# A change to a kernel

A Trainium2 kernel in Tile. Each change is traced through the code before it is run; then its result is given, and at the end why.

## The inputs

From the reference program:

~~~python
D_MODEL = 1024
BATCH = 1
SEQ = 512
DEPTH = 1
GRID_W = 64
CTX_LEN = 256
D_HYENA = 512
HYENA_ORDER = 2
FILTER_EMB = 33
FILTER_WIDTH = 64
FILTER_TARGET = 1e-2
FAST_DECAY_PCT = 0.3
SLOW_DECAY_PCT = 1.5
N_HEADS = 4
HEAD_DIM = 64
D_ATTN = N_HEADS * 2 * HEAD_DIM
ROPE_BASE = 10000.0
Q_BLOCK = 128
D_FF = ((8 * D_MODEL + 3 * 256 - 1) // (3 * 256)) * 256
EPS = 1e-6
OFF_Q = (HYENA_ORDER + 1) * D_HYENA
OFF_K = OFF_Q + D_ATTN
OFF_V = OFF_K + D_ATTN
OFF_G = OFF_V + D_ATTN
N_COLS = OFF_G + 2 * D_MODEL
DEPTH_2 = 2
N_MIXERS = 2
CHUNK = 128
GMLP_WIDTH = 2 * D_MODEL
GMLP_GROUPS = 8
GMLP_GROUP_DIM = GMLP_WIDTH // GMLP_GROUPS
FOX_HEAD_DIM = 64
FOX_HEADS = D_MODEL // FOX_HEAD_DIM
FOX_WIDTH = FOX_HEADS * FOX_HEAD_DIM
D_FF_2 = 4 * D_MODEL
N_GMLP = (DEPTH_2 + 1) // 2
N_FOX = DEPTH_2 // 2
RMS_EPS = 1e-6
LN_EPS = 1e-5
_drawn_inputs = setup_inputs
def setup_inputs(seed=0):
    out = dict(first_inputs(seed))
    for name, value in second_inputs(seed + 1).items():
        if name != "x":
            out[name + "_2"] = value
    return out
def setup_inputs(seed=0):
    import zlib
    import numpy as np
    out = dict(_drawn_inputs(seed))
    spreads = {}
    factors = {'g_mix_post': 2.955,
     'g_ffn_post': 3.081,
     'hy_conv_b': 8.0,
     'hy_f_b1': 3.416,
     'hy_f_b2': 2.826,
     'hy_f_freq': 8.0,
     'lambda_q1': 8.0,
     'lambda_k1': 8.0,
     'lambda_q2': 3.493,
     'att_subln_g': 4.174,
     'gmlp_ln_g_2': 7.426,
     'gmlp_ln_b_2': 7.322,
     'fox_q_g_2': 8.0,
     'fox_k_g_2': 8.0,
     'mix_norm_g_2': 3.221}
    for name, (base, spread) in spreads.items():
        noise = np.random.default_rng([zlib.crc32(name.encode()), seed]).standard_normal(out[name].shape)
        drawn = base * np.exp(spread * noise) if base else spread * noise
        out[name] = __import__('jax').numpy.asarray(drawn.astype(out[name].dtype))
    for name, factor in factors.items():
        out[name] = (out[name] * factor).astype(out[name].dtype)
    return out
~~~

## The kernel

This version passes the check below. Parts that the changes do not touch are left out, as marked.

~~~python
import math
from contextlib import ExitStack
import numpy as np
import concourse.bass as bass
import concourse.tile as tile
from concourse import mybir
F32 = mybir.dt.float32
F32R = mybir.dt.float32r
I32 = mybir.dt.int32
AF = mybir.ActivationFunctionType
ALU = mybir.AluOpType
AX = mybir.AxisListType
P = 128
T = 512
D = 1024
KD = D // P
LC = 256
NH = 4
FF = 2816
NFT = FF // P
FF2 = 4096
E2 = 2048
FH = 16
RT2 = math.sqrt(0.5)
V_BADA, V_GMIXPRE, V_GMIXPOST, V_GFFNPRE, V_GFFNPOST = 0, 48, 56, 64, 72
V_MIX2, V_MLP2 = 80, 96
V_CW, V_CB = 112, 148
V_SUBLN, V_LNG, V_LNB, V_QG, V_KG = 160, 161, 177, 193, 194
V_N = 195
def host_consts():
# ... lines 31 to 60 left out
    L = T
# ... lines 62 to 67 left out
    zc = z[idx].T
    deltas = np.abs(np.linspace(math.log(1e-2) / 1.5, math.log(1e-2) / 0.3, 512, dtype=f4))
    dec = np.exp((-t[:, None] * deltas[None, :]).astype(f4).astype(np.float64))
    decc = dec[idx]
    decc[L] = 0.0
    decc = decc.reshape(4, 2, P, 512).transpose(0, 2, 1, 3).reshape(4, P, 1024)
    half = 16
    inv = (f4(10000.0) ** (-np.arange(half, dtype=f4) / f4(half))).astype(f4)
    pos = np.arange(T)
    d = np.arange(P) % 64
# ... lines 78 to 88 left out
    return {
        "dft": dft.astype(f4), "zc": zc.astype(f4), "decay": decc.astype(f4), "rope": rope.astype(f4),
        "sel": sel.astype(f4),
        "bones": bones.astype(f4), "ident": np.eye(P, dtype=f4),
    }
def host_layout(inp):
    g = {k: np.asarray(v) for k, v in inp.items()}
    o = {}
    def col(v):
        return np.asarray(v).reshape(-1, P).T
    def wa(w):
        k, n = w.shape
        return w.reshape(k // P, P, n // P, P).transpose(2, 1, 0, 3).reshape(n // P, P, k)
    def wb(w):
        k, n = w.shape
        return w.reshape(k // 256, 2, P, n // 512, 512).transpose(3, 0, 2, 1, 4).reshape(n // 512, k // 256, P, 1024)
    def pair(a):
        n, _, k = a.shape
        return a.reshape(n // 2, 2, P, k).transpose(0, 2, 1, 3).reshape(n // 2, P, 2 * k)
    o["x"] = g["x"][0].reshape(4, P, D)
    o["ctx"] = g["ctx"][0].reshape(2, P, D)
    o["cc"] = np.stack([g["c"][0], g["c_ctx"]]).reshape(2, KD, P).transpose(2, 1, 0).reshape(P, 2 * KD)
    o["c_row"] = np.stack([g["c"][0], g["c_ctx"]])
# ... lines 112 to 155 left out
        o[f"w_m1_{i}"] = wa(g["mlp_w1_2"][i])
        o[f"w_m2_{i}"] = wa(g["mlp_w2_2"][i])
    o.update(host_consts())
    return {k: np.ascontiguousarray(v) for k, v in o.items()}
class VTile:
    def __init__(self, pool, shape, dtype, name):
        self.pool, self.shape, self.dtype, self.name = pool, tuple(shape), dtype, name
        self.writers, self.readers = [], []
        self.fin = 0.0
        self.real = None
class View:
    __slots__ = ("t", "ops", "part", "free")
    def __init__(self, t, ops=(), part=None, free=None):
        self.t, self.ops = t, ops
        self.part = part if part is not None else np.arange(t.shape[0])
        self.free = free if free is not None else np.arange(int(np.prod(t.shape[1:]))).reshape(t.shape[1:])
    @property
    def shape(self):
        return (len(self.part),) + self.free.shape
    def _with(self, op, part, free):
        return View(self.t, self.ops + (op,), part, free)
    def __getitem__(self, idx):
        i = idx if isinstance(idx, tuple) else (idx,)
        return self._with(("get", idx), self.part[i[0]], self.free[i[1:]] if i[1:] else self.free)
    def bitcast(self, dt):
        return self._with(("bitcast", dt), self.part, self.free)
    def unsqueeze(self, ax):
        return self._with(("unsqueeze", ax), self.part, np.expand_dims(self.free, ax - 1))
    def to_broadcast(self, shape):
        return self._with(("to_broadcast", shape), self.part, np.broadcast_to(self.free, tuple(shape[1:])))
    def rearrange(self, pat, **sizes):
        lhs, rhs = [x.split("(") for x in pat.split("->")]
        names = lhs[1].split(")")[0].split()
        head = lhs[0].split()
        assert len(head) == 1 and rhs[0].split()[0] == head[0]
        n = self.free.shape[0]
        known = int(np.prod([sizes[a] for a in names if a in sizes]))
        dims = [sizes[a] if a in sizes else n // known for a in names]
        out = rhs[0].split()[1:]
        return self._with(("rearrange", pat, sizes), self.part, self.free.reshape(dims).transpose([names.index(a) for a in out]))
    def resolve(self):
        ap = self.t.real
        for op in self.ops:
            if op[0] == "get":
                ap = ap[op[1]]
            elif op[0] == "rearrange":
                ap = ap.rearrange(op[1], **op[2])
            else:
                ap = getattr(ap, op[0])(op[1])
        return ap
    def region(self):
        if self.t.pool in PSUM_POOLS:
            return (0, P, int(self.free.min()) // T, int(self.free.max()) // T + 1)
        return (int(self.part[0]), int(self.part[-1]) + 1, int(self.free.min()), int(self.free.max()) + 1)
PSUM_POOLS = ("ps",)
def overlap(a, b):
    return a is None or b is None or (a[0] < b[1] and b[0] < a[1] and a[2] < b[3] and b[2] < a[3])
class Op:
    __slots__ = ("i", "eng", "call", "args", "kw", "preds", "succs", "cost", "allocs", "gate", "table", "start", "end", "npred", "ready", "lead", "bytes")
ACT_TABLE = {"Exp": "e", "Tanh": "e", "Ln": "l", "Silu": "s", "Sin": "s", "Gelu_apprx_tanh": "u"}
DMA_ENG = {"sync": "SP", "gpsimd": "POOL", "scalar": "ACT"}
class Recorder:
    def __init__(self):
        self.ops = []
        self.gate, self.lead = [], 8000.0
        for e in ("tensor", "vector", "scalar", "gpsimd", "sync"):
            setattr(self, e, RecEngine(self, e))
    def add(self, eng, call, args, kw):
        op = Op()
        op.i, op.call, op.args, op.kw = len(self.ops), call, args, kw
        op.eng = eng
        op.gate, op.lead, op.allocs = list(self.gate), self.lead, []
        outs, ins = [], []
        vs = [a for a in args if isinstance(a, View)]
        if "out" in kw:
            outs.append(kw["out"])
            ins += vs
        elif vs and vs[0] is args[0]:
            outs.append(vs[0])
            ins += vs[1:]
        else:
            ins += vs
        if call == "tensor_tensor_reduce":
            outs.append(ins.pop())
        if kw.get("accum_out") is not None:
            outs.append(kw["accum_out"])
        ins += [v for k, v in kw.items() if k not in ("out", "accum_out") and isinstance(v, View)]
        preds = set()
        for v in ins:
            t, r = v.t, v.region()
            preds.update(o for o, q in t.writers if overlap(q, r))
            assert t.writers, (t.name, call)
        for v in outs:
            t, r = v.t, v.region()
            preds.update(o for o, q in t.writers if overlap(q, r))
            preds.update(o for o, q in t.readers if overlap(q, r))
        for v in ins:
            v.t.readers.append((op.i, v.region()))
        for v in outs:
            t, r = v.t, v.region()
            if not t.writers:
                op.allocs.append(t)
            if r is not None:
                inside = lambda q: q is not None and r[0] <= q[0] and q[1] <= r[1] and r[2] <= q[2] and q[3] <= r[3]
                t.writers = [w for w in t.writers if not inside(w[1])]
                t.readers = [w for w in t.readers if not inside(w[1]) or w[0] == op.i]
            t.writers.append((op.i, r))
        preds.discard(op.i)
        op.preds = preds
        self.cost(op, outs, ins)
        self.ops.append(op)
        return op
    def cost(self, op, outs, ins):
        n = max([int(np.prod(v.shape[1:])) for v in ins] + [int(np.prod(v.shape[1:])) for v in outs])
        psum = any(v.t.pool in PSUM_POOLS for v in ins + outs)
        op.table, op.bytes = None, 0
        c = op.call
        if c == "dma_start":
            v = (outs + ins)[0]
            op.bytes = 4 * int(np.prod(v.shape))
            op.cost = 60.0 if op.eng == "SP" else 1000.0
        elif op.eng == "PE":
            n = int(np.prod(outs[0].shape[1:]))
            if c == "transpose":
                op.cost = 107.0
            else:
                wide = any(v.t.dtype == F32 and not any(o[0] == "bitcast" for o in v.ops) for v in ins)
                op.cost = max(107.0, n * (1.67 if wide else 0.4215))
        elif op.eng == "DVE":
            fast = c in ("tensor_copy", "tensor_scalar", "memset") and not psum
            op.cost = n * (0.521 if fast else 1.042) + 65.0
        elif op.eng == "ACT":
            op.cost = n * 0.833 + 93.0 + (93.0 if op.kw.get("accum_out") is not None else 0.0)
            extra = [a for a in op.args[2:] if isinstance(a, View)] + [v for k, v in op.kw.items() if k in ("scale", "bias") and isinstance(v, View)]
            op.cost += 93.0 * bool(extra) + 50.0 * (len(extra) > 1)
            f = op.args[2] if c == "activation" else None
            op.table = ACT_TABLE.get(f.name) if f is not None else None
        else:
            op.cost = (n * 165.0 + 300.0) if op.kw.get("op") == ALU.pow else n * 2.2 + 100.0
    def schedule(self, caps, ahead=4000, backlog=8000.0):
        import heapq
        ops = self.ops
        for o in ops:
            o.succs, o.npred, o.ready, o.start, o.end = [], len(o.preds), 0.0, None, None
        uses, span = {}, {}
        for o in ops:
            for v in self.views(o):
                span[v.t] = (span.get(v.t, (o.i,))[0], o.i)
        load = {p: np.zeros(len(ops) + 1, np.int32) for p in caps}
        for t, (a, b) in span.items():
            if t.pool in caps:
                load[t.pool][a:b + 1] += 1
        for p in caps:
            assert load[p].max() <= caps[p], (p, load[p].max(), caps[p], ops[int(load[p].argmax())].i)
        for o in ops:
            for p in o.preds:
                ops[p].succs.append(o.i)
            for t in {v.t for v in self.views(o)}:
                uses[t] = uses.get(t, 0) + 1
        free = dict(caps)
        engs = ("SP", "PE", "ACT", "DVE", "POOL")
        avail = {e: [] for e in engs}
        ready = {e: [] for e in engs}
        busy = {e: 0.0 for e in engs}
        table = None
        bw = 0.0
        events = []
        head = 0
        def push(o):
            heapq.heappush(avail[o.eng], (o.ready, o.i))
        for o in ops:
            if not o.npred:
                push(o)
        now = 0.0
        heapq.heappush(events, (0.0, 0, None))
        done = 0
        while done < len(ops):
            if not events:
                left = [o for o in ops if o.start is None][:5]
                raise RuntimeError(f"stuck at {now}: {[(o.i, o.eng, o.call, [t.name for t in o.allocs]) for o in left]} {free}")
            now = events[0][0]
            while events and events[0][0] <= now:
                _, _, ev = heapq.heappop(events)
                if ev is not None:
                    free[ev] += 1
            progress = True
            while progress:
                progress = False
                while head < len(ops) and ops[head].start is not None:
                    head += 1
                for e in engs:
                    if busy[e] > now:
                        continue
                    while avail[e] and avail[e][0][0] <= now:
                        heapq.heappush(ready[e], heapq.heappop(avail[e])[1])
                    pick, skipped, alt = None, [], None
                    while ready[e]:
                        i = heapq.heappop(ready[e])
                        o = ops[i]
                        if i - head > ahead:
                            skipped.append(i)
                            break
                        ok = True
                        need = {}
                        for t in o.allocs:
                            if t.pool in caps:
                                need[t.pool] = need.get(t.pool, 0) + 1
                        for p, k in need.items():
                            if free[p] < k or (i > head and load[p][head:i].max() + k > caps[p]):
                                ok = False
                        if ok and o.gate:
                            for g in o.gate:
                                if ops[g].start is None or ops[g].end > now + o.lead:
                                    ok = False
                                    if ops[g].start is not None:
                                        heapq.heappush(events, (ops[g].end - o.lead, -1, None))
                                    break
                        if ok and o.call == "dma_start" and bw > now + backlog:
                            ok = False
                            heapq.heappush(events, (bw - backlog, -1, None))
                        if ok and e == "ACT" and o.table and table and o.table != table and alt is None:
                            alt = i
                            continue
                        if ok and alt is not None and i - alt > 300:
                            skipped.append(i)
                            break
# ... lines 382 to 384 left out
                        skipped.append(i)
                        if len(skipped) > 60:
                            break
                    if pick is None and alt is not None:
                        pick, alt = alt, None
                    if alt is not None:
                        skipped.append(alt)
                    for s in skipped:
                        heapq.heappush(ready[e], s)
                    if pick is None:
                        if avail[e]:
                            heapq.heappush(events, (avail[e][0][0], -1, None))
                        continue
                    o = ops[pick]
                    progress = True
                    cost = o.cost
                    if e == "ACT" and o.table and o.table != table:
                        cost += 1283.0
                        table = o.table
                    o.start = now
                    busy[e] = now + cost
                    if o.call == "dma_start":
                        bw = max(bw, now + cost) + o.bytes / 330.0
                        o.end = bw + 2000.0
                    else:
                        o.end = now + cost
                    done += 1
                    heapq.heappush(events, (busy[e], -1, None))
                    for t in o.allocs:
                        if t.pool in caps:
                            free[t.pool] -= 1
                            load[t.pool][head:o.i] += 1
                    for t in {v.t for v in self.views(o)}:
                        uses[t] -= 1
                        t.fin = max(t.fin, o.end)
                        if not uses[t] and t.pool in caps:
                            load[t.pool][head:span[t][1] + 1] -= 1
                            heapq.heappush(events, (t.fin + 100.0, o.i, t.pool))
                    for s in o.succs:
                        q = ops[s]
                        lat = 0.0 if q.eng == o.eng == "PE" else (60.0 if q.eng == o.eng else 200.0)
                        q.ready = max(q.ready, o.end + lat)
                        q.npred -= 1
                        if not q.npred:
                            push(q)
                            heapq.heappush(events, (max(q.ready, now), -1, None))
        self.total = max(o.end for o in ops)
        return sorted(ops, key=lambda o: (o.start, o.i))
    @staticmethod
    def views(o):
        return [v for v in list(o.args) + list(o.kw.values()) if isinstance(v, View)]
    def issue(self, nc, order, pools):
        names = {"PE": nc.tensor, "DVE": nc.vector, "ACT": nc.scalar, "POOL": nc.gpsimd, "SP": nc.sync}
        for o in order:
            for v in self.views(o):
                t = v.t
                if t.real is None:
                    t.real = pools[t.pool](t)
            args = [a.resolve() if isinstance(a, View) else a for a in o.args]
            kw = {k: a.resolve() if isinstance(a, View) else a for k, a in o.kw.items()}
            getattr(names[o.eng], o.call)(*args, **kw)
class RecEngine:
    ENG = {"tensor": "PE", "vector": "DVE", "scalar": "ACT", "gpsimd": "POOL", "sync": "SP"}
    def __init__(self, rec, name):
        self._rec, self._eng = rec, self.ENG[name]
    def __getattr__(self, call):
        return lambda *a, **k: self._rec.add(self._eng, call, a, k)
class Builder:
    def __init__(self, ctx, tc, A, out, dbg=None):
        self.ctx, self.tc, self.A, self.out, self.dbg = ctx, tc, A, out, dbg or {}
        self.nc = tc.nc
        self.uid = 0
        self.bg = []
        self.ada_i, self.ada_on = 0, False
    def pump(self, n=1):
        for _ in range(n):
            if self.bg:
                self.bg.pop(0)()
                if self.ada_on and self.ada_i < 24:
                    self.ada_step()
    def nm(self, s):
        self.uid += 1
        return f"{s}_{self.uid}"
    def a(self, dt=F32, n=T):
        return View(VTile("a", [P, T], dt, self.nm("a")))
    def t(self, dt=F32):
        return View(VTile("t", [P, T], dt, self.nm("t")))
    def s(self, n, dt=F32):
        return View(VTile("s", [P, 32], dt, self.nm("s")))[:, :n]
    def w(self, pool, dt, name):
        return View(VTile(pool, [P, 1024], dt, name))
    def ps(self):
        return View(VTile("ps", [P, T], F32, self.nm("ps")))
    def dump(self, name, aps):
        if name in self.dbg:
            for dst, src in zip(self.dbg[name], aps):
                self.nc.gpsimd.dma_start(dst, src)
    def wload(self, src, after=()):
        nc = self.nc
        nc.gate = [w[0] for v in after for w in v.t.writers]
        n = src.shape[-1]
        raw = self.w("wr", F32, self.nm("wr"))
        hi = self.w("wh", F32R, self.nm("wh"))
        lo = self.w("wl", F32R, self.nm("wl"))
        nc.sync.dma_start(raw[:, :n], src)
        nc.gate = []
        nc.scalar.copy(hi[:, :n], raw[:, :n])
        nc.vector.tensor_tensor(lo[:, :n], raw[:, :n], hi[:, :n].bitcast(F32), op=ALU.subtract)
        return hi, lo
    def wkeep(self, src, after=()):
        nc = self.nc
        nc.gate = [w[0] for v in after for w in v.t.writers]
        raw = self.w("wr", F32, self.nm("wr"))
        nc.sync.dma_start(raw[:], src)
        nc.gate = []
        return [self.split(raw[:, e * T:(e + 1) * T]) for e in range(2)]
    def split(self, src, n=T, pool=None):
        nc = self.nc
        hi, lo = self.a(F32R), self.a(F32R)
        nc.scalar.copy(hi[:, :n], src)
        nc.vector.tensor_tensor(lo[:, :n], src, hi[:, :n].bitcast(F32), op=ALU.subtract)
        return hi, lo
# ... lines 507 to 519 left out
    def dup(self, x):
        out = []
        for i in range(2):
            d = self.a(F32R)
            for j in range(2):
                self.nc.gpsimd.dma_start(d[64 * j:64 * j + 64], x[64 * i:64 * i + 64])
            out.append(d)
        return out
    def mm3(self, ps, w, x, start, stop):
        mm = self.nc.tensor.matmul
        mm(ps, w[0], x[0], start=start, stop=False)
        mm(ps, w[0], x[1], start=False, stop=False)
        mm(ps, w[1], x[0], start=False, stop=stop)
    def lin(self, chunks, X, evac, extra=None):
        kt = sum(c[1] for c in chunks)
        ps = self.ps()
# ... lines 536 to 545 left out
    def tok_rms(self, xs, r):
        nc = self.nc
        m = self.s(3)
        for e in range(2):
            junk = self.t()
            nc.scalar.activation(junk[:], xs[e], AF.Square, scale=1.0 / 32, accum_out=m[:, e:e + 1])
        nc.vector.scalar_tensor_tensor(m[:, 2:3], m[:, 0:1], 1e-6, m[:, 1:2], op0=ALU.add, op1=ALU.add)
        nc.gpsimd.tensor_tensor(r, m[:, 2:3], self.mhalf[:, :1], op=ALU.pow)
    def to_feat(self, ys):
        out = []
        for e in range(2):
            ps = self.ps()
            for k in range(4):
                self.nc.tensor.transpose(ps[:, k * P:(k + 1) * P], ys[e][:, k * P:(k + 1) * P], self.ident[:])
                out.append(ps[:, k * P:(k + 1) * P])
        return out
    def tok_scaled(self, xs, r):
        ys = []
        for e in range(2):
            y = self.t()
            self.nc.vector.tensor_scalar(y[:], xs[e], r, None, op0=ALU.mult)
            ys.append(y)
        return ys
    def modulated(self, fs, G, sh, dst):
        nc = self.nc
        for k, f in enumerate(fs):
            if k % 4 == 0:
                tk = self.t()
            t = tk[:, (k % 4) * P:(k % 4 + 1) * P]
            if k % 2:
                nc.scalar.activation(t, f, AF.Identity, scale=G[:, k:k + 1], bias=sh[:, k:k + 1])
            else:
                nc.vector.tensor_scalar(t, f, G[:, k:k + 1], sh[:, k:k + 1], op0=ALU.mult, op1=ALU.add)
            nc.scalar.copy(dst[k][0], t)
            nc.vector.tensor_tensor(dst[k][1], t, dst[k][0].bitcast(F32), op=ALU.subtract)
    def load_tok(self, src, n=4):
        out = []
        for c in range(n):
            xc = [self.a(), self.a()]
            for e in range(2):
                self.nc.sync.dma_start(xc[e][:], src[c][:, e * T:(e + 1) * T])
            out.append(xc)
        return out
    def spill_tok(self, xt):
        out = []
        for xc in xt:
            d = View(VTile("dram", [P, D], F32, self.nm("xd")))
            for e in range(2):
                self.nc.gpsimd.dma_start(d[:, e * T:(e + 1) * T], xc[e][:])
            out.append(d[:])
        return out
# ... lines 597 to 612 left out
    def rsqrt(self, v, n, div, eps, r=None):
        nc = self.nc
        m = self.s(n)
        nc.vector.tensor_scalar(m, v, 1.0 / div, eps, op0=ALU.mult, op1=ALU.add)
        if r is None:
            r = self.s(n)
        nc.gpsimd.tensor_tensor(r, m, self.mhalf[:, :n], op=ALU.pow)
        return r
    def bcast(self, r, nch):
        R = self.ps()
        for c in range(nch):
            self.nc.tensor.transpose(R[:, c * P:(c + 1) * P], r[:, c:c + 1].to_broadcast([P, P]), self.ident[:])
        return R
    CAPS = {"a": 64, "t": 7, "s": 24, "wr": 4, "wh": 3, "wl": 3, "cb": 2, "ps": 8}
    def build(self):
        tc, A = self.tc, self.A
        self.nc = nc = Recorder()
        def const(shape, name, dt=F32):
            return View(VTile("const", shape, dt, name))
        self.const = const
        self.ident = const([P, P], "ident")
# ... lines 634 to 647 left out
        for k in range(KD):
            nc.sync.dma_start(self.out[k * P:(k + 1) * P, :], self.x[k][:])
        order = nc.schedule(self.CAPS)
        print("model", nc.total)
        ctx = self.ctx
        psum = bass.MemoryType.PSUM
        pools = {}
        def pool(key, space=None):
            kw = {"space": space} if space is not None else {}
            p = ctx.enter_context(tc.tile_pool(name=key, bufs=self.CAPS.get(key, 1), **kw))
            tag = {"tag": key} if key in self.CAPS else {}
            pools[key] = lambda t: p.tile(list(t.shape), t.dtype, **(tag or {"tag": t.name}), name=t.name)
        for key in ("const", "a", "t", "s", "wr", "wh", "wl", "cb"):
            pool(key)
        pool("dram", bass.MemoryType.DRAM)
        pool("ps", psum)
        ctx.enter_context(tc.manual_schedule())
        nc.issue(tc.nc, order, pools)
    def silu_c(self):
        nc, A = self.nc, self.A
        self.cc = self.const([P, 2 * KD], "cc")
        nc.gpsimd.dma_start(self.cc[:], A["cc"])
        self.scc = self.const([P, 2 * KD], "scc")
        nc.scalar.activation(self.scc[:], self.cc[:], AF.Silu)
        self.cb = self.c_bcast(0)
    def c_bcast(self, s):
        cb = View(VTile("cb", [P, 1024], F32, f"cb{s}"))
        self.nc.sync.dma_start(cb[:], self.A["c_row"][s:s + 1].to_broadcast([P, 1024]))
        self.nc.scalar.activation(cb[:], cb[:], AF.Silu)
        return cb
    def row_dot(self, raw, cb, out, dst):
        self.nc.vector.tensor_tensor_reduce(out, raw[:], cb[:], 1.0, 0.0, ALU.mult, ALU.add, dst)
# ... lines 680 to 709 left out
    def shift(self, j, cb, o):
        init = self.vec[:, V_BADA + j:V_BADA + j + 1]
        for e in range(2):
            junk = self.t()
            dst = self.m1[:, o + j:o + j + 1]
            self.nc.vector.tensor_tensor_reduce(junk[:], self.ada_s[j][e][:], cb[:, e * T:(e + 1) * T], 1.0, init, ALU.mult, ALU.add, dst)
            init = dst
# ... lines 717 to 741 left out
    def sin(self, ps, b, f, dsts):
# ... lines 743 to 752 left out
        top = math.pi * (1 - 2e-7)
        nc.vector.tensor_scalar(a[:], a[:], top, -top, op0=ALU.min, op1=ALU.max)
        for j, d in enumerate(dsts):
            nc.scalar.activation(d, a[64 * j:64 * j + 64], AF.Sin)
# ... lines 757 to 769 left out
        ps = self.ps()
# ... lines 771 to 773 left out
        ps = self.ps()
# ... lines 775 to 780 left out
    def dmats(self, j, n, after):
        pr = self.wkeep(self.A["dft"][j], after)
        return [tuple(q[:, (i % 4) * P:(i % 4 + 1) * P] for q in pr[i // 4]) for i in range(n)]
# ... lines 784 to 786 left out
        nc.gate = self.late if n else []
# ... lines 788 to 802 left out
        nc.gate = []
# ... lines 804 to 850 left out
        def two(f, g):
            a, b = self.t(), self.t()
            f(a[:])
            g(b[:])
            return prep(a), prep(b)
# ... lines 856 to 864 left out
    def dft2(self, m0, x0, m1, x1):
        ps = self.ps()
        self.mm3(ps[:], m0, (x0[0][:], x0[1][:]), True, False)
        self.mm3(ps[:], m1, (x1[0][:], x1[1][:]), False, True)
        return ps
    def dft_fwd(self, i, d, a, b):
        if i == 0:
            return self.dft2(d[0], a, d[1], b), self.dft2(d[2], a, d[3], b)
        return self.dft2(d[0], a, d[1], b), self.dft2(d[0], b, d[2], a)
    def dload(self, src):
        t = self.a()
        self.nc.gpsimd.dma_start(t[:], src)
        return t
    def conv(self, u, gate, n):
        nc = self.nc
        tt, stt = nc.vector.tensor_tensor, nc.vector.scalar_tensor_tensor
        inv = []
        def sb(ps):
            t = self.a()
            nc.scalar.copy(t[:], ps[:])
            return t
# ... lines 886 to 931 left out
    def block1_mix(self):
# ... lines 933 to 938 left out
        def rows(src, n, o):
            xt = self.load_tok(src, n)
            for c, xc in enumerate(xt):
                r = rx[:, o + c:o + c + 1]
                self.tok_rms([x[:] for x in xc], r)
                for x in xc:
                    nc.vector.tensor_scalar(x[:], x[:], r, None, op0=ALU.mult)
            return xt
# ... lines 947 to 970 left out
        H = list(operands(xt, self.m1[:, 16:24], self.m1[:, 0:8]))
        HC = []
        def ctx_operands():
            ct = rows(A["ctx"], 2, 4)
            cbc = self.c_bcast(1)
            for j in range(KD):
                self.shift(j, cbc, 8)
            HC.extend(operands(ct, self.m1[:, 24:32], self.m1[:, 8:16]))
# ... lines 979 to 982 left out
        def roped(ps):
            r, u = self.a(), self.t()
            nc.vector.stream_shuffle(u[:], ps[:], swap)
            tt(r[:], ps[:], rope[0][:], op=ALU.mult)
            tt(u[:], u[:], rope[1][:], op=ALU.mult)
            tt(r[:], r[:], u[:], op=ALU.add)
            return r
        Qs, Ks, Vs = {}, {}, {}
        def with_ctx(w, h, evac):
            pc = self.ps()
            def ext(k, hi, lo):
                self.mm3(pc[:, :LC], (hi, lo), HC[k], k == 0, k == KD - 1)
            self.lin([(w[h], KD)], H, lambda ps: evac(ps, pc), ext)
        def proj_q(h):
            def ev(ps):
                Qs[h] = self.stack_q(roped(ps))
            self.lin([(A["w_q"][h], KD)], H, ev)
        def proj_k(h):
            def ev(ps, pc):
                hi, lo = self.split(roped(ps)[:])
                c = self.a(F32R)
                nc.scalar.copy(c[:, :LC], pc[:, :LC])
                tt(c[:, LC:], pc[:, :LC], c[:, :LC].bitcast(F32), op=ALU.subtract)
                k1, k2, kc = self.dup(hi), self.dup(lo), self.dup(c)
                Ks[h] = [((k1[i][:], k2[i][:]), (kc[i][:, :LC], kc[i][:, LC:])) for i in range(2)]
            with_ctx(A["w_k"], h, ev)
        def proj_v(h):
            def ev(ps, pc):
# ... lines 1011 to 1018 left out
                V = self.split(pt[:])
# ... lines 1020 to 1027 left out
            def evac(ps):
                u = self.t()
                w = [vec[:, V_CW + 12 * i + j:V_CW + 12 * i + j + 1] for i in range(3)]
                nc.scalar.activation(u[:], ps[:], AF.Identity, bias=vec[:, V_CB + j:V_CB + j + 1], scale=w[1])
                stt(u[:, 1:T], ps[:, 0:T - 1], w[0], u[:, 1:T], op0=ALU.mult, op1=ALU.add)
                stt(u[:, 0:T - 1], ps[:, 1:T], w[2], u[:, 0:T - 1], op0=ALU.mult, op1=ALU.add)
                pt = self.ps()
                for c in range(4):
                    nc.tensor.transpose(pt[:, c * P:(c + 1) * P], u[:, c * P:(c + 1) * P], self.ident[:])
                ut = self.t()
                nc.scalar.copy(ut[:], pt[:])
                nc.gpsimd.dma_start(ud[j // 4][:].rearrange("q (c f) -> q c f", c=4)[:, :, (j % 4) * P:(j % 4 + 1) * P], ut[:].rearrange("q (c f) -> q c f", c=4))
# ... lines 1040 to 1057 left out
        O = self.att_norm(osb)
        Y = [None] * KD
        def att_up(pj):
            hi, lo = self.wload(A["w_attup"][pj], O[0][:1])
            for e in range(2):
                ps = self.ps()
                for k in range(4):
                    sl = slice((e * 4 + k) * P, (e * 4 + k + 1) * P)
                    self.mm3(ps[:], (hi[:, sl], lo[:, sl]), (O[k][0][:], O[k][1][:]), k == 0, k == 3)
                Y[2 * pj + e] = self.a()
                nc.scalar.mul(Y[2 * pj + e][:], ps[:], 0.5)
        def gate_att(j):
            def ev(ps):
                t = self.t()
                nc.scalar.activation(t[:], ps[:], AF.Tanh, scale=0.5)
                stt(Y[j][:], t[:], 1.0, Y[j][:], op0=ALU.add, op1=ALU.mult)
            self.lin([(A["w_g"][8 + j], KD)], H, ev)
        G = [None] * KD
        def gate_hy(j):
            def ev(ps):
                G[j] = self.a()
                nc.scalar.activation(G[j][:], ps[:], AF.Tanh, scale=0.5)
            self.lin([(A["w_g"][j], KD)], H, ev)
# ... lines 1081 to 1089 left out
        Z = []
# ... lines 1091 to 1110 left out
    def post(self, w, X, g, src, tail):
# ... lines 1112 to 1115 left out
        GP = []
# ... lines 1117 to 1122 left out
        def prods(k, c, W):
            xh, xl = X[k][0][:, c * P:(c + 1) * P], X[k][1][:, c * P:(c + 1) * P]
            for e in range(2):
                o = acc[c][e][:]
                mm(o, xh, W[e][0], start=k == 0, stop=False)
                mm(o, xh, W[e][1], start=False, stop=False)
                mm(o, xl, W[e][0], start=False, stop=k == nk - 1)
        for k in range(nk - tail):
            hi, lo = self.wload(w[k], X[k][:1])
            W = [(hi[:, e * T:(e + 1) * T], lo[:, e * T:(e + 1) * T]) for e in range(2)]
# ... lines 1133 to 1147 left out
    def spill_x(self):
        xd = [View(VTile("dram", [P, T], F32, self.nm("xd"))) for k in range(KD)]
        for k in range(KD):
            self.nc.gpsimd.dma_start(xd[k][:], self.x[k][:])
        return xd
    def load_x(self, src):
        self.x = [self.a() for _ in range(KD)]
        for k in range(KD):
            self.nc.gpsimd.dma_start(self.x[k][:], src[k])
    def diff_attention(self, Qs, Ks, Vs):
        nc, A = self.nc, self.A
        tt, stt = nc.vector.tensor_tensor, nc.vector.scalar_tensor_tensor
        NK = T + LC
# ... lines 1161 to 1171 left out
        for h in range(NH):
            Qst, Kst = Qs[h], Ks[h]
            Ax, Ac = [], []
            for c in range(4):
# ... lines 1176 to 1178 left out
                for i in range(2):
                    S = self.ps()
# ... lines 1181 to 1216 left out
    def att_norm(self, osb):
# ... lines 1218 to 1228 left out
        O = []
        for h in range(NH):
            R = self.bcast(r[:, 4 * h:4 * h + 4], 4)
# ... lines 1232 to 1235 left out
    def ffn(self, x1):
        nc, A = self.nc, self.A
        tt = nc.vector.tensor_tensor
        H = [(self.a(F32R), self.a(F32R)) for _ in range(KD)]
# ... lines 1240 to 1242 left out
        W = []
# ... lines 1244 to 1260 left out
        def evg(ps):
            t = self.t()
            nc.scalar.activation(t[:], ps[:], AF.Silu)
            keep["g"] = t
        def evu(ps):
            g = keep["g"]
            tt(g[:], ps[:], g[:], op=ALU.mult)
            hid.append(self.split(g[:]))
        ps = [self.ps() for _ in W]
# ... lines 1270 to 1284 left out
    def scaled(self, g0):
        nc = self.nc
        out = []
        for k in range(KD):
            t = self.t()
            nc.vector.tensor_scalar(t[:], self.x[k][:], self.vec[:, g0 + k:g0 + k + 1], None, op0=ALU.mult)
            out.append(self.split(t[:]))
        return out
    def norm2(self, g0):
        X = self.scaled(g0)
        r, R = self.rms_stats([x[:] for x in self.x])
        Rs = self.a()
        self.nc.scalar.copy(Rs[:], R[:])
        return X, r, Rs
    def lin_b(self, w, ng, X, evac, W):
        mm = self.nc.tensor.matmul
        def prods(ps, c, kp, hl):
            for j in range(2):
                k = 2 * kp + j
                xh, xl = X[k][0][:, c * P:(c + 1) * P], X[k][1][:, c * P:(c + 1) * P]
                mm(ps[:], xh, hl[j][0], start=k == 0, stop=False)
                mm(ps[:], xh, hl[j][1], start=False, stop=False)
                mm(ps[:], xl, hl[j][0], start=False, stop=k == KD - 1)
        def load(g, kp):
            hi, lo = self.wload(w[g, kp], X[2 * kp][:1])
            return [(hi[:, j * T:(j + 1) * T], lo[:, j * T:(j + 1) * T]) for j in range(2)]
# ... lines 1311 to 1323 left out
    def gmlp(self, x2):
        nc, A = self.nc, self.A
        tt, stt = nc.vector.tensor_tensor, nc.vector.scalar_tensor_tensor
        X = [(self.a(F32R), self.a(F32R)) for _ in range(KD)]
# ... lines 1328 to 1354 left out
        def evv(g, c, ps):
            t = self.a()
            nc.scalar.activation(t[:], ps[:], AF.Gelu_apprx_tanh, scale=r[:, c:c + 1])
            v[c][g] = t
        self.lin_b(A["w_gv"], 4, X, evv, Wv)
        Rp = self.bcast(r, 4)
        R = self.a()
# ... lines 1362 to 1381 left out
        def lin_u(j):
            def ev(ps):
                t = self.t()
                tt(t[:], ps[:], R[:], op=ALU.mult)
                nc.scalar.activation(t[:], t[:], AF.Gelu_apprx_tanh)
                us[j] = t
            self.lin([(A["w_gu"][j], KD)], X, ev)
# ... lines 1389 to 1401 left out
        for half in range(2):
            U = []
# ... lines 1404 to 1410 left out
                def evo(ps, j=j):
                    tt(self.x[j][:], self.x[j][:], ps[:], op=ALU.add)
# ... lines 1413 to 1422 left out
                def ev1(ps):
                    t, s = self.t(), self.t()
                    stt(t[:], ps[:], 0.0, R[:], op0=ALU.max, op1=ALU.mult)
                    nc.scalar.activation(s[:], t[:], AF.Square)
                    hid.append(self.split(s[:]))
                self.lin([(w1[ch * 16 + j], KD)], X, ev1)
            for j in range(KD):
                def ev2(ps, j=j):
                    tt(self.x[j][:], self.x[j][:], ps[:], op=ALU.add)
                self.lin([(w2[j][:, (2 * ch + e) * 1024:(2 * ch + e + 1) * 1024], 8) for e in range(2)], hid, ev2)
        self.dump(f"x{4 + 2 * i}", [x[:] for x in self.x])
    def fox(self):
# ... lines 1435 to 1449 left out
        ps = self.ps()
# ... lines 1451 to 1479 left out
        def proj_qk(nm_, w, g0, o, j):
            def ev(ps):
                t = self.a()
                tt(t[:], ps[:], R[:], op=ALU.mult)
# ... lines 1484 to 1498 left out
        def proj_v(j):
            def ev(ps):
                v = self.t()
                tt(v[:], ps[:], R[:], op=ALU.mult)
                pt = self.ps()
                for c_ in range(4):
                    nc.tensor.transpose(pt[:, c_ * P:(c_ + 1) * P], v[:, c_ * P:(c_ + 1) * P], self.ident[:])
                Vs[j] = self.split(pt[:])
            self.lin([(A["w_xv"][j], KD)], X, ev)
        def gate(j):
            def ev(ps):
                t = self.t()
                tt(t[:], ps[:], R[:], op=ALU.mult)
                gs[j] = self.a()
                nc.scalar.activation(gs[j][:], t[:], AF.Tanh, scale=0.5)
            self.lin([(A["w_xg"][j], KD)], X, ev)
        def projs(j):
            return [lambda: proj_qk("q", "w_xq", V_QG, 0, j), lambda: proj_qk("k", "w_xk", V_KG, 64, j), lambda: proj_v(j)]
        for f in projs(0):
            f()
        O = []
        for j in range(KD):
# ... lines 1521 to 1524 left out
            V = Vs[j]
# ... lines 1526 to 1528 left out
            for i in range(2):
# ... lines 1530 to 1539 left out
                for c_ in range(4):
                    n = (c_ + 1) * P
                    S = self.ps()
# ... lines 1543 to 1545 left out
                    L = self.a()
# ... lines 1547 to 1576 left out
            def evo(ps, j=j):
                tt(self.x[j][:], self.x[j][:], ps[:], op=ALU.add)
            self.lin([(A["w_xo"][j], KD)], G, evo)
        self.dump("x5", [x[:] for x in self.x])
def emit(tc, A, out, dbg=None):
    with ExitStack() as ctx:
        Builder(ctx, tc, A, out, dbg).build()
def kernel(**inputs):
# ... lines 1585 to 1589 left out
    for name, a in arrs.items():
        arrays[f"in_{name}_dram"] = a
        A[name] = nc.dram_tensor(f"in_{name}_dram", a.shape, mybir.dt.from_np(a.dtype), kind="ExternalInput").ap()
    out = nc.dram_tensor("out_0_dram", (D, T), F32, kind="ExternalOutput").ap()
# ... lines 1594 to 1599 left out
~~~

## The check

Each version is built for the chip and then run in the instruction-level simulator with its race detector on. The run must end, and the outputs must be finite and agree with the reference within bounds. A version can fail by a data race, a semaphore race, a deadlock, NaN or inf, wrong values, a read of memory that it has not written, or a refusal by the build. The simulator fills memory that was never written with NaN and refuses most reads of bytes that still belong to an earlier tile. Tile gives a tile its slot at its first write; tiles of one tag take their slots in the order in which the code first writes them, while other ready work may be reordered; a deadlock over slots is found when the kernel is built.

## Change 1, to the kernel above

~~~diff
--- before.py
+++ after.py
@@ -213,6 +213,9 @@
 class Op:
     __slots__ = ("i", "eng", "call", "args", "kw", "preds", "succs", "cost", "allocs", "gate", "table", "start", "end", "npred", "ready", "lead", "bytes")
 ACT_TABLE = {"Exp": "e", "Tanh": "e", "Ln": "l", "Silu": "s", "Sin": "s", "Gelu_apprx_tanh": "u"}
+LATENCY = {("PE", "PE"): 2.0, ("PE", "ACT"): 198.0, ("PE", "DVE"): 197.0, ("ACT", "ACT"): 142.0, ("ACT", "DVE"): 132.0,
+           ("ACT", "PE"): 170.0, ("DVE", "DVE"): 127.0, ("DVE", "ACT"): 128.0, ("DVE", "PE"): 203.0, ("POOL", "ACT"): 61.0,
+           ("POOL", "DVE"): 60.0}
 DMA_ENG = {"sync": "SP", "gpsimd": "POOL", "scalar": "ACT"}
 class Recorder:
     def __init__(self):
@@ -273,7 +276,7 @@
         if c == "dma_start":
             v = (outs + ins)[0]
             op.bytes = 4 * int(np.prod(v.shape))
-            op.cost = 60.0 if op.eng == "SP" else 1000.0
+            op.cost = 525.0 if op.eng == "SP" else 1020.0
         elif op.eng == "PE":
             n = int(np.prod(outs[0].shape[1:]))
             if c == "transpose":
@@ -283,9 +286,10 @@
                 op.cost = max(107.0, n * (1.67 if wide else 0.4215))
         elif op.eng == "DVE":
             fast = c in ("tensor_copy", "tensor_scalar", "memset") and not psum
-            op.cost = n * (0.521 if fast else 1.042) + 65.0
+            scalars = sum(isinstance(a, View) for a in op.args[2:4]) if "scalar" in c else int(c == "tensor_tensor_reduce" and isinstance(op.args[4], View))
+            op.cost = n * (0.521 if fast else 1.042) + 68.0 + 61.0 * scalars * (n > 1)
         elif op.eng == "ACT":
-            op.cost = n * 0.833 + 93.0 + (93.0 if op.kw.get("accum_out") is not None else 0.0)
+            op.cost = n * 0.833 + (52.0 if ins[0].t.pool in PSUM_POOLS else 93.0) + (93.0 if op.kw.get("accum_out") is not None else 0.0)
             extra = [a for a in op.args[2:] if isinstance(a, View)] + [v for k, v in op.kw.items() if k in ("scale", "bias") and isinstance(v, View)]
             op.cost += 93.0 * bool(extra) + 50.0 * (len(extra) > 1)
             f = op.args[2] if c == "activation" else None
@@ -404,8 +408,8 @@
                     o.start = now
                     busy[e] = now + cost
                     if o.call == "dma_start":
-                        bw = max(bw, now + cost) + o.bytes / 330.0
-                        o.end = bw + 2000.0
+                        bw = max(bw, now + (1100.0 if e == "SP" else 1670.0)) + o.bytes / 340.0
+                        o.end = bw + 900.0
                     else:
                         o.end = now + cost
                     done += 1
@@ -422,7 +426,7 @@
                             heapq.heappush(events, (t.fin + 100.0, o.i, t.pool))
                     for s in o.succs:
                         q = ops[s]
-                        lat = 0.0 if q.eng == o.eng == "PE" else (60.0 if q.eng == o.eng else 200.0)
+                        lat = LATENCY.get((o.eng, q.eng), 160.0)
                         q.ready = max(q.ready, o.end + lat)
                         q.npred -= 1
                         if not q.npred:
~~~

### Trace

1. The diff, hunk by hunk.
- Hunk 1 adds the dict `LATENCY`, keyed by engine pairs. No buffer, bank or tag is touched.
- Hunk 2 changes the modelled `op.cost` of `dma_start` (60 to 525 for SP, 1000 to 1020 otherwise).
- Hunk 3 adds `scalars` to the DVE cost, reading `op.args[2:4]` and `op.args[4]`, and makes the ACT cost read `ins[0].t.pool`.
- Hunk 4 changes `bw` and `o.end` for DMAs inside `schedule`.
- Hunk 5 replaces `lat` by `LATENCY.get((o.eng, q.eng), 160.0)`.
No instruction, operand, shape, wait or entry of `CAPS` is added or removed. The effect is a different `order` handed to `issue`.

2. Can `op.args[4]` raise an index error? It is evaluated only when `"scalar" in c` is false and `c == "tensor_tensor_reduce"`, because `and` short-circuits. `row_dot` passes `(out, raw[:], cb[:], 1.0, 0.0, ALU.mult, ALU.add, dst)`: eight positional arguments, `args[4]` is 0.0, so `scalars` is 0. `shift` passes eight as well, `args[4]` is `init`, a View, so `scalars` is 1. The slice `op.args[2:4]` never raises, even for short tuples. Both printed calls are safe.

3. Can `ins[0]` be missing for an ACT op? A DMA issued from `nc.scalar` takes the earlier branch `if c == "dma_start"`. For `activation(junk[:], xs[e], ...)`, `vs[0] is args[0]` gives `outs=[junk]`, `ins=[xs[e]]`. For `copy(hi, raw)` and `mul(Y, ps, 0.5)` there is one input View. For `activation(cb[:], cb[:], AF.Silu)` there are two View objects, so `ins` holds the second. Every printed ACT compute call has a source operand, and `.t.pool` exists on each `VTile`.

4. Do the `LATENCY` keys match? `RecEngine.ENG` yields "PE", "DVE", "ACT", "POOL", "SP". Pairs with SP, pairs ending in POOL, and POOL to PE fall to the default 160.0. All values are positive.

5. Does the new order still place a producer before its consumer? The order is `sorted(ops, key=lambda o: (o.start, o.i))`. A successor gets `q.ready = max(q.ready, o.end + lat)` and becomes pickable only under `avail[e][0][0] <= now`. For compute, `o.end = now + cost` with cost above zero. For a DMA from SP at `now = 0`, 128×1024 fp32: bytes 524288, `bw = 1100 + 1542 = 2642`, `o.end = 3542`. For PE to PE: start 0, cost 107, ready 109, which now exceeds `busy` by 2, and the line `heappush(events, (max(q.ready, now), -1, None))` wakes the loop at 109. A successor therefore starts strictly later than each predecessor, whatever the constants.

6. Is the predecessor set complete enough to survive any reorder? This is the real exposure, since a missing edge could have been hidden by the old timing. `add` records read-after-write from `t.writers`, and write-after-write and write-after-read for outputs. `region()` is a bounding box over partitions and flat free indices, so strided views such as the `rearrange` in the conv `evac` over-approximate. Pruning drops only entries `inside` the new write, and that write already has them as predecessors through `overlap`, so order carries transitively. `bitcast` keeps element indices, and F32 and F32R views share the same index space. In `region`, `self.part[0]` and `self.part[-1]` bound a contiguous slice such as `d[64 * j:64 * j + 64]`. `accum_out` and the last argument of `tensor_tensor_reduce` are moved to `outs`; in `shift`, trip e=1 reads `init = dst` and writes `dst`, both recorded against trip e=0. No gap appears in the printed lines.

7. Do accumulation groups stay in order? For a `ps` tile `region()` returns `(0, P, 0, 1)` for any column range, since T=512 is the whole tile. Each matmul into a tile therefore depends on the previous writer of that tile, and the three matmuls of `mm3` and the k=0 to k=7 chain of `with_ctx` form a strict chain. Other groups may interleave on PE, but on other tiles; a [128, 512] fp32 tile is 2 KiB per partition, one full bank. The Trainium skill, PSUM — Partial Sum Buffer, states that a first matmul clears written-bits only in the bank holding its output and that matmuls complete in program order, so interleaving across banks leaves each sum intact.

8. Can two engines meet in one bank? In `roped`, readers are both DVE. In `split(pt[:])`, ACT reads `pt` and DVE reads `pt` and `hi`, so the second depends on the first. In `modulated`, ACT and DVE read column slices of one `ps` tile with no recorder edge between readers. Semaphores come from Tile, which serialises same-bank pairs of two engines within a tile in either issue order; the recorder emits none itself. The diff does not change which tiles these are.

9. Can the new order exceed a pool's slots and deadlock? The check `load[p].max() <= caps[p]` uses program-order spans and is independent of cost. A pick needs `free[p] >= k`; `free` falls at the first writer and rises only at `t.fin + 100.0`, after the last user has started and ended. In the sorted order, every user of the released tile precedes the op that takes its slot. With `ps` at 8, at most 8 tiles are open at any point of the issued list, matching `bufs=8`. Every dependency, slot releases included, points backwards in one list, so in-order engine queues can always advance the earliest unfinished op. No cycle forms.

10. Can `schedule` raise "stuck"? The op at `head` has all predecessors started and is the lowest index on its engine's heap. It skips the `load` test through `i > head`. Early allocations are admitted only if `load[p][head:i].max() + k <= caps[p]` and then add `load[head:o.i] += 1`, reserving room for older ops. A gate names earlier writers, already started for the head, and pushes a wake event. The backlog test pushes `bw - backlog`, which lies above `now`; the new `bw` is still monotone. The head always proceeds.

11. The lines that set `pick` (382 to 384) and the parts of `lin`, `conv`, `fox`, `diff_attention` and others are left out; nothing is assumed about them.

12. Do values move? Each accumulation chain and in-place update such as `tt(self.x[j][:], self.x[j][:], ps[:])` keeps its order through `preds`, so the arithmetic is identical. A tile's first writer is still fixed by the same edges, and `assert t.writers` is unaffected by cost. SBUF and PSUM sizes are unchanged.

13. Weighing. No certain fault was found. The riskiest effect is the new issue order: slot reuse in `ps`, `t`, `wh` and `wl`, closed by `free[p] < k` with release at `t.fin + 100.0`, and data order, closed by `q.ready = max(q.ready, o.end + lat)`. The riskiest new access is `ins[0].t.pool`, closed by every printed ACT compute call carrying a source View. The residual risk is a dependency not expressed through Views. The forecast is a pass.

Verdict before the run: it passes the check (chance of passing: 88 in 100).

### Result

The version deadlocked.

~~~text
DeadlockException: Deadlock detected!
Tile ps_658_2902 (needed by I-2903, InstMatmult from kernel.py::449) is waiting for a slot of tag 'ps' of pool 'ps' (bufs=8); all of that tag's slots are held by ps_643_2865, ps_647_2883, ps_650_2716, ps_673_2818, ps_674_2812, ps_675_2828, ps_680_2846, ps_681_2842.
Tile a_649_2898 (needed by I-2899, InstTensorTensor from kernel.py::449) is waiting for a slot of tag 'a' of pool 'a' (bufs=64); all of that tag's slots are held by a_1225_2029, a_1226_2035, a_1243_2045, a_1244_2054, a_1261_2061, a_1262_2355, a_1279_2363, a_1280_2485, a_134_595, a_135_603, a_138_457, a_139_493, a_142_619, a_143_631, a_146_480, a_147_505, a_150_627, a_151_637, a_154_485, a_155_516, a_158_633, a_159_641, a_162_590, a_163_600, a_453_1743, a_488_2039, a_489_2056, a_490_2047, a_553_2401, a_554_2422, a_555_2439, a_556_2453, a_557_2379, a_558_2471, a_574_2545, a_575_2579, a_577_2527, [cut]
Tile wr_792_3243 (needed by I-3244, InstDMACopy from kernel.py::449) is waiting for a slot of tag 'wr' of pool 'wr' (bufs=4); all of that tag's slots are held by wr_748_3143, wr_895_2809, wr_906_2831, wr_915_2891.
If the tiles on a line above must be live at the same time, raise bufs= for their tag or give some of them another tag.
  line 1598, in kernel: with tile.TileContext(nc) as tc:
~~~

## Trying a fix

All 64 `a` slots are held (that list is cut) while a_649_2898 waits for I-2899. ps_658_2902 waits for I-2903 with eight `ps` slots held, and wr_792_3243 with four `wr`. The recorder charges a slot only to the first recorded writer, through `op.allocs`. Writers of disjoint regions get no edge: `dup` writes `d[64 * j:64 * j + 64]` in two DMAs. When a slot test skips j=0, j=1 has empty `allocs` and may start first. It takes a real slot while `free` is unchanged, so another tile is admitted too many. Column writes in `modulated` and `tok_rms` have the same hole. The changed DMA costs and `LATENCY` likely exposed it. Each later writer has to follow the charged one; an edge in `add` covers every site and keeps the spans valid.

~~~diff
--- before.py
+++ after.py
@@ -162,4 +162,5 @@
         self.pool, self.shape, self.dtype, self.name = pool, tuple(shape), dtype, name
         self.writers, self.readers = [], []
+        self.first = None
         self.fin = 0.0
         self.real = None
@@ -253,4 +254,6 @@
             preds.update(o for o, q in t.writers if overlap(q, r))
             preds.update(o for o, q in t.readers if overlap(q, r))
+            if t.first is not None:
+                preds.add(t.first)
         for v in ins:
             v.t.readers.append((op.i, v.region()))
@@ -259,4 +262,5 @@
             if not t.writers:
                 op.allocs.append(t)
+                t.first = op.i
             if r is not None:
                 inside = lambda q: q is not None and r[0] <= q[0] and q[1] <= r[1] and r[2] <= q[2] and q[3] <= r[3]
~~~

The charged writer now starts before every other writer of its tile, so `free` falls no later than the real slot is taken and the issued list stays within `CAPS`. All added edges point to earlier records, so no cycle arises, and no tile or byte is added. The order changes again, and disjoint writers look serial to the model. A slot fault resting on a left-out line, or an untracked dependency, could still appear. A pass is likely. Chance of passing: 85 in 100.

The patched version passed the check.

The pass confirms that the added edges remove the deadlock, but not which tile went uncharged; the patched version was not run on a chip. The patch cures the fault and keeps the new costs. "Each later writer has to follow the charged one" is too strong: charging whichever writer is issued first would also do. The edges also reach `const` and `dram` tiles, which have no counted slots. The try's "disjoint writers look serial to the model" is too strong as well: each later writer follows the first one, but later writers of disjoint regions still have no edge between them. The edges also change the order, so the pass alone does not separate the two effects; the argument for the cause rests on the printed lines of `add` and `schedule`.

## Why change 1 failed

By the check's stated rule, Tile gives a slot at a tile's first write as issued, so a scheduler's count is sound only if it is charged no later than that write. The uncharged pieces stand in the passing kernel too, protected only by the order that the old costs produced.

On a chip. The build stops while the instructions are being ordered, so no program exists and nothing reaches a chip.

The trace in hindsight. Step 9 went wrong. It said "`free` falls at the first writer" and applied this to `ps`, where `region()` covers the whole tile and chains all writers. It assumed that the first writer in program order is also the first issued for `a`, `t` and `s`.

Step 6 had the evidence: it quoted `d[64 * j:64 * j + 64]` as a contiguous slice that `region()` bounds, but looked only for missing data edges. Partitions 0 to 63 and 64 to 127 need no data edge, yet they share one slot.

Step 12's "A tile's first writer is still fixed by the same edges" is false for such tiles. Step 9's "Every dependency, slot releases included, points backwards in one list" and step 13's closure by `free[p] < k` fall with it. The patched version makes step 12's sentence true by adding the edge to `t.first`. The printed code shows the deadlock as possible under a new order, not as certain.

To carry over. When a change alters only the costs of a kernel's own scheduler, check that its slot count is charged no later than the first write as issued. Look for pool tiles written in disjoint pieces, where a later piece carries no allocation and can be issued while the pool is full.
